# A change to a kernel

A Trainium2 kernel in Tile. Each change is traced through the code before it is run; then its result is given, and at the end why.

## The inputs

From the reference program:

~~~python
D_MODEL = 1024
BATCH = 1
SEQ = 256
DEPTH = 1
DEC_BATCH = 1
DEC_SEQ = 2048
PAST_LEN = 128
GLA_HEADS = 4
GLA_WIDTH = D_MODEL // 2
GLA_DV = GLA_WIDTH // GLA_HEADS
GLA_DK = GLA_DV // 2
GLA_KWIDTH = GLA_HEADS * GLA_DK
GLA_GATE_RANK = 16
GLA_GATE_TAU = 16.0
GLA_CHUNK = 64
SGU_HEADS = 4
SGU_WIDTH = D_MODEL // 4
SGU_HEAD_DIM = SGU_WIDTH // SGU_HEADS
SGU_CHUNK = 128
POOL_WINDOWS = (2, 4, 8, 16)
POOL_GROUPS = len(POOL_WINDOWS)
POOL_WIDTH = D_MODEL // 4
POOL_GROUP_DIM = POOL_WIDTH // POOL_GROUPS
MIX_WIDTH = GLA_WIDTH + SGU_WIDTH + POOL_WIDTH
D_FF = ((8 * D_MODEL // 3 + 127) // 128) * 128
EPS = 1e-6
IN_PARTS = (GLA_KWIDTH, GLA_KWIDTH, GLA_WIDTH, GLA_WIDTH, 2 * GLA_GATE_RANK,
            SGU_WIDTH, SGU_WIDTH, POOL_WIDTH)
IN_WIDTH = sum(IN_PARTS)
IN_SPLITS = tuple(int(s) for s in np.cumsum(IN_PARTS)[:-1])
kernel_name = "hybrid_gla_sgu_pool_encoder"
_first_inputs = setup_inputs
_narrow_inputs = setup_inputs
~~~

The reference program's inputs, by name, type and shape:

~~~text
x_prompt: float32 [1, 256, 1024]
x_sample: float32 [1, 2048, 1024]
norm1_g: float32 [1, 1024]
w_in: float32 [1, 1024, 2336]
gla_gate_w2: float32 [1, 2, 16, 256]
gla_gate_b: float32 [1, 2, 256]
gla_norm_g: float32 [1, 512]
sgu_ln_g: float32 [1, 256]
sgu_ln_b: float32 [1, 256]
sgu_w: float32 [1, 4, 128, 128]
sgu_b: float32 [1, 4, 128]
pool_w: float32 [1, 4, 64, 64]
pool_scale: float32 [1, 256]
w_o: float32 [1, 1024, 1024]
norm2_g: float32 [1, 1024]
w_ffn_in: float32 [1, 1024, 5632]
conv_w: float32 [1, 3, 2816]
conv_b: float32 [1, 2816]
w_ffn_out: float32 [1, 2816, 1024]
norm_f: float32 [1024]
~~~

## The kernel

This version passes the check below. Parts that the changes do not touch are left out, as marked.

~~~python
import heapq
from contextlib import ExitStack
import numpy as np
import concourse.bass as bass
import concourse.tile as tile
from concourse import mybir
from concourse._compat import with_exitstack
F32 = mybir.dt.float32
F32R = mybir.dt.float32r
U8 = mybir.dt.uint8
AF = mybir.ActivationFunctionType
ALU = mybir.AluOpType
PSUM = bass.MemoryType.PSUM
DRAM = bass.MemoryType.DRAM
P = 128
D = 1024
KD = D // P
S_SAMPLE = 2048
S_PROMPT = 256
T = S_SAMPLE + S_PROMPT
NT = T // P
DFF = 2816
NJ = DFF // P
EPS = 1e-6
# ... lines 25 to 32 stand in the diff
AB = dict(acc=2, sq=1, hh=2, rb=1)
HG = 6
PG = 1
HW1 = 656
EV = 0
# ... lines 38 to 44 stand in the diff
GD1 = (2, 2, 2, 2, 2, 2)
GF1 = (1, 1, 1, 2, 1, 4)
HP = (5, 3, 3, 3)
HL = (2, 2)
# ... lines 49 to 57 stand in the diff
C_MF = 384
C_MB = 512
C_CI = 640
# ... lines 61 to 66 left out
V_G2 = 16
V_NF = 24
V_SB = 32
# ... lines 70 to 83 stand in the diff
    def add(self, gen, delay=0):
        self.n += 1
        heapq.heappush(self.heap, (self.pos + delay, self.n, gen))
    def step(self):
        at, n, gen = heapq.heappop(self.heap)
        try:
            d = next(gen)
        except StopIteration:
            return
        heapq.heappush(self.heap, (max(at, self.pos) + d, n, gen))
    def tick(self):
        self.pos += 1
        while self.heap and self.heap[0][0] <= self.pos:
            self.step()
    def flush(self):
        while self.heap:
            self.step()
@with_exitstack
def trunk(ctx: ExitStack, tc: tile.TileContext, xT, wa, wb, gw2, gb, rows, wsT, plw, wo, w1, w2, vec, cst, yT):
# ... lines 103 to 109 stand in the diff
    def ps(name):
# ... lines 111 to 123 stand in the diff
    d_b = {(b, kk): dr.tile([P, 7, CW], F32, name=f"db{b}_{kk}") for b in range(1, len(BLOCKS)) for kk in range(4)}
    cs = const.tile([P, C_N], F32, name="cs")
    vc = const.tile([P, V_N], F32, name="vc")
# ... lines 127 to 137 left out
    def split(hi, lo, src, scale=None, eng=None):
        if scale is None:
            SC.activation(hi, src, AF.Copy)
            (eng or V).tensor_tensor(out=lo, in0=src, in1=hi.bitcast(F32), op=ALU.subtract)
        else:
            SC.activation(hi, src, AF.Copy, scale=scale)
            V.scalar_tensor_tensor(out=lo, in0=src, scalar=scale, in1=hi.bitcast(F32),
                                   op0=ALU.mult, op1=ALU.subtract)
    def mm3(out, lh, ll, rhs_h, rhs_l, first, last):
        TE.matmul(out, lh, rhs_h, start=first, stop=False)
        TE.matmul(out, lh, rhs_l, start=False, stop=False)
# ... lines 149 to 164 stand in the diff
        PAD = 8
        xs, post = {}, {}
        def load1(i):
            xt = xpool.tile([P, KD, P], F32, tag="xt", name="xt")
            SY.dma_start(out=xt, in_=xT[i])
            xs[i] = [xt]
        def prep1(i):
            xt = xs[i][0]
            xh = xpool.tile([P, KD, P], F32R, tag="xh", name="xh")
            xl = xpool.tile([P, KD, P], F32R, tag="xl", name="xl")
            if i:
                split(xh, xl, xt)
            else:
                for k in range(0, KD, 4):
                    split(xh[:, k:k + 4], xl[:, k:k + 4], xt[:, k:k + 4])
                    if not k:
                        yield
            sq = sp.tile([P, KD, P], F32, tag="sq", name="sq", bufs=1)
# ... lines 183 to 188 left out
        xs[0] = [xt]
        SY.dma_start(out=xt[:, 0:4], in_=xT[0][:, 0:4])
        SY.dma_start(out=vc, in_=vec)
        first = prep1(0)
        next(first)
        for k in range(KD):
            for c0, c1 in ((0, HW1), (HW1, W1C)):
                raw = rawt("rawa")
                SY.dma_start(out=raw[:, 0:c1 - c0], in_=wa[k][:, c0:c1])
                split(wh[k][:, 0, c0:c1], wh[k][:, 1, c0:c1], raw[:, 0:c1 - c0], vc[:, V_G1 + k:V_G1 + k + 1])
            if k == 0:
                SY.dma_start(out=xt[:, 4:8], in_=xT[0][:, 4:8])
                load1(1)
                next(first, None)
            if k == 1:
                next(prep1(1), None)
        SY.dma_start(out=cs, in_=cst)
# ... lines 206 to 209 left out
        zr = rawt("zr")[0:98]
        for r in range(3):
            SY.dma_start(out=zr[32 * r:32 * r + 32, 0:512], in_=gw2)
        SY.dma_start(out=zr[96:98, 0:512], in_=gb)
        zw = sp.tile([98, 512], F32R, name="zw", bufs=1)
        SC.activation(zw, zr[:, 0:512], AF.Copy)
        V.tensor_tensor(out=zw[32:64], in0=zr[32:64, 0:512], in1=zw[32:64].bitcast(F32), op=ALU.subtract)
        zl = sp.tile([98, 512], F32R, tag="qd", name="zl", bufs=1)
        V.tensor_tensor(out=zl[96:98], in0=zr[96:98, 0:512], in1=zw[96:98].bitcast(F32), op=ALU.subtract)
        SY.dma_start(out=zw[97:98].bitcast(F32), in_=zl[97:98].bitcast(F32))
# ... lines 220 to 228 stand in the diff
            GP.memset(t_[96:98].bitcast(F32), 1.0)
        def stat1(i):
            pss = ps("pss")
            TE.matmul(pss[:, 0:1], xs[i][2][:, 0], ones[:, 0:1], start=True, stop=True)
            ms = sp.tile([P, 1], F32, tag="ms", name="ms")
# ... lines 234 to 239 left out
        def main1(tiles):
            p1 = {i: sp.tile([P, W1C], F32, tag="p1", name="p1", bufs=3) for i in tiles}
            pm = {i: [(ps if n else pmt)(f"pm{g}") for g in range(3)] for n, i in enumerate(tiles)}
            def mm(i, k, g):
                xh, xl, _ = xs[i]
# ... lines 245 to 250 stand in the diff
                        for g in ((0, 1, 2) if i == 0 else (2, 0, 1)):
                            mm(i, k, g)
                    if k in (2, 5) and k // 3 < len(tiles):
                        stat1(tiles[k // 3])
                def end():
                    for n, i in enumerate(tiles):
                        for g in (2, 0, 1):
                            evac1(i, p1[i], pm[i], g)
                        pipe.add(post1(i, p1[i]), 2 + 8 * n)
# ... lines 260 to 273 left out
        def post1(i, p1):
# ... lines 275 to 295 left out
            e1 = sp.tile([P, 512], F32, tag="e1", name="e1", bufs=1)
# ... lines 297 to 333 left out
            qT = sp.tile([P, 512], F32, tag="qT", name="qT")
            kT = sp.tile([P, 512], F32, tag="kT", name="kT", bufs=1)
# ... lines 336 to 342 left out
            if not last_of:
                nx = sp.tile([P, 512], F32, tag="sx", name="sx")
            if first_of:
                SC.activation(nx[0:64], pu[0:64], AF.Copy)
            else:
# ... lines 348 to 350 left out
                                op=ALU.mult)
                GP.dma_start(out=d_e[i - 1], in_=sx)
                if nx is not None:
# ... lines 354 to 360 stand in the diff
                    TE.matmul(pa[:, h * P:(h + 1) * P], kT[64 * e:64 * e + 64, h * P:(h + 1) * P],
                              qT[64 * e:64 * e + 64, h * P:(h + 1) * P], start=True, stop=True)
                V.copy_predicated(h4(at), msk[:, e:e + 1].to_broadcast([P, 4, P]), h4(pa))
            at = sp.tile([P, 512], F32, tag="at", name="at", bufs=1)
            V.tensor_tensor(out=at, in0=a0, in1=a1, op=ALU.add)
# ... lines 366 to 369 left out
            os_ = sp.tile([P, 512], F32, tag="os", name="os", bufs=1)
# ... lines 371 to 386 left out
        def pool_tile(i, xp, first, last):
            W = 2 * PAD + P
            s2 = sp.tile([P, 2, W], F32, tag="s2", name="s2", bufs=1)
            s4 = sp.tile([P, 2, W], F32, tag="s4", name="s4", bufs=1)
# ... lines 391 to 398 left out
            for (r0, b, sw) in ((0, 0, s2[:, 0]), (64, 0, s4[:, 0]), (0, 1, s8), (64, 1, s16)):
# ... lines 400 to 406 left out
                V.scalar_tensor_tensor(out=dd[r, b], in0=sw[r, PAD:PAD + P], scalar=cs[r, C_IW + b:C_IW + b + 1],
                                       in1=xp[r, b, PAD:PAD + P], op0=ALU.mult, op1=ALU.subtract)
                if r0:
                    yield PG
            co = sp.tile([P, 2, 2, P], F32R, tag="co", name="co", bufs=1)
            split(co[:, 0], co[:, 1], dd)
            GP.dma_start(out=d_c[i], in_=co.bitcast(F32))
        def wo_prep(c):
            raw = rawt("rawo")
            rv = raw.rearrange("p (k n) -> p k n", k=KD)
            SY.dma_start(out=rv, in_=wo[c])
            yield 8
            V.tensor_tensor(out=rv, in0=rv, in1=vc[:, V_SO:V_SO + KD].rearrange("p (k e) -> p k e", e=1).to_broadcast([P, KD, P]),
                            op=ALU.mult)
            yield 8
            pf = ps("pf")
# ... lines 423 to 429 stand in the diff
            if 1 <= i < NT - 1:
                next(prep1(i + 1), None)
            if 2 <= i < 2 + KD:
                pipe.add(wo_prep(i - 2), 1)
            if i >= 12 and len(pre) < NRAW:
                k = len(pre)
                pre[k] = rawt("rawb")
                SY.dma_start(out=pre[k], in_=wb[k])
            if i == 0:
# ... lines 439 to 444 stand in the diff
        wp = w2p
        s2p = pool("s2", 2)
        sp2 = s2p
# ... lines 448 to 450 left out
        xs, ld = {}, {}
        ready = pipe.pos + 34
        def hold(d):
            return max(d, ready - pipe.pos)
        def load2(i):
            xt = xpool.tile([P, KD, P], F32, tag="xt", name="xt2")
            SY.dma_start(out=xt, in_=xT[i])
# ... lines 458 to 461 left out
            else:
                SY.dma_start(out=sl[64:128], in_=d_e[i][64:128])
# ... lines 464 to 505 left out
        def sgu2(i, pm, get, t0):
# ... lines 507 to 532 left out
            mh, ml = get()
# ... lines 534 to 537 left out
            hi, src = mh[:, 4:6, t0:t0 + P], pt[:, 0:256].rearrange("p (b t) -> p b t", t=P)
# ... lines 539 to 541 left out
        def gate2(i, pm, box, get, t0):
# ... lines 543 to 553 left out
            mh, ml = get()
# ... lines 555 to 558 left out
            hi, src = mh[:, 0:4, t0:t0 + P], pt.rearrange("p (b t) -> p b t", t=P)
            SC.activation(hi, src, AF.Copy)
            yield 1
            V.tensor_tensor(out=ml[:, 0:4, t0:t0 + P], in0=src, in1=hi.bitcast(F32), op=ALU.subtract)
        def pool2(i, get, t0):
            mh, ml = get()
            SY.dma_start(out=mh[:, 6:8, t0:t0 + P].bitcast(F32), in_=d_c[i][:, 0])
            SY.dma_start(out=ml[:, 6:8, t0:t0 + P].bitcast(F32), in_=d_c[i][:, 1])
            return
            yield
        def main2(i, n, get, t0):
            xh, xl = xs[i]
            box = {}
            pipe.add(gla2(i, box), 2)
            pm = [pmt(f"qm{g}") for g in range(2)]
            def mm(k, g):
                mm3(pm[g], xh[:, k], xl[:, k], wh[k][:, 0, g * 512:(g + 1) * 512], wh[k][:, 1, g * 512:(g + 1) * 512],
# ... lines 576 to 581 stand in the diff
                        if g and k + 3 < KD:
                            w2prep(k + 3)
                        mm(k, g)
                pipe.add(sgu2(i, pm[1], get, t0))
            else:
                for k in range(KD):
                    mm(k, 1)
                pipe.add(sgu2(i, pm[1], get, t0))
                for k in range(KD):
                    mm(k, 0)
# ... lines 592 to 611 stand in the diff
            for s, m in SUPERS[u]:
                SY.dma_start(out=xr[:, o:o + m], in_=xT[s:s + m, :, c].rearrange("i p t -> p i t"))
                o += m
            return xr
        def stat2(u, acc, alloc):
            pn = ps("pn2")
            for q in range(len(tiles_of[u])):
                o = q % 2 * P
                TE.matmul(pn[:, q:q + 1], acc[q // 2][:, o:o + P], ones[:, 0:1], start=True, stop=True)
            yield 1
            o = 0
            for s, m in SUPERS[u]:
# ... lines 624 to 626 left out
            for s, m in SUPERS[u]:
                GP.tensor_tensor(out=r2[:, s:s + m], in0=r2[:, s:s + m], in1=mhalf[:, 0:m], op=ALU.pow)
            yield 3
            if u < EARLY:
                hjobs.append(u)
                if len(hjobs) == 1:
                    hpipe.add(hmake(alloc))
        def hmake(alloc):
            while hjobs:
                u = hjobs[0]
                n = len(tiles_of[u]) * P
                for o in range(0, n, 256):
# ... lines 639 to 649 left out
                    for c in range(KD + 1):
                        if c < KD:
                            h[c] = alloc("hh")[:, 0:w]
                            SY.dma_start(out=h[c], in_=d_x[u][:, c, o:o + w])
                        if c:
# ... lines 655 to 657 left out
                            SY.dma_start(out=d_h[u][:, c - 1, o:o + w], in_=h.pop(c - 1))
                        yield HG
                hjobs.pop(0)
        def store(dst, src):
            SY.dma_start(out=dst, in_=src)
# ... lines 663 to 680 stand in the diff
            width = 256
            alloc = atmp if between else lambda name: box2["acc"].tile([P, 256], F32, tag=name, name=name, bufs=AB[name])
            acc = [alloc("acc") for _ in range(0, n, width)]
            def sums(c, xf):
                for a, o in zip(acc, range(0, n, width)):
                    w = min(width, n - o)
                    sq = alloc("sq") if c else a
                    SC.activation(sq[:, 0:w], xf[:, o:o + w], AF.Square)
                    yield 1
# ... lines 690 to 709 stand in the diff
                    opipe.add(store(d_x[u][:, c], xf), 1)
                    opipe.add(sums(c, xf), 2)
                else:
                    SY.dma_start(out=d_x[u][:, c], in_=xf)
                    for _ in sums(c, xf):
                        pass
            pipe.add(stat2(u, acc, alloc), 8)
        box2 = {}
        def order_of(runs):
            return [t for s, m in runs for t in reversed(range(s, s + m))]
        def getter(s):
            def get():
                if "o" not in box2:
# ... lines 723 to 728 stand in the diff
            return get
        seq = [(u, t) for u, ts in enumerate(tiles_of) for runs in (SUPERS[u],) for t in order_of(runs)]
        def wbload(k):
            pre[k] = rawt("rawb")
            SY.dma_start(out=pre[k], in_=wb[k])
        def w2prep(k):
            for cols in ((slice(512, 1024), slice(0, 512)) if k == 0 else (slice(0, 1024),)):
                split(wh[k][:, 0, cols], wh[k][:, 1, cols], pre[k][:, cols], vc[:, V_G1 + k:V_G1 + k + 1])
            if k + NRAW < KD:
                wbload(k + NRAW)
        for _ in load2(seq[0][1]):
# ... lines 740 to 744 left out
        SY.dma_start(out=ws, in_=wsT)
        SY.dma_start(out=rw, in_=rows.partition_broadcast(P))
        due = None
        for n, (u, i) in enumerate(seq):
            if n == 0 or seq[n - 1][0] != u:
                get = getter(u)
            if n == 1:
                ctx.enter_context(tc.manual_schedule(engines={getattr(mybir.EngineType, e) for e in MAN}))
            if n + 1 < len(seq):
                pipe.add(load2(seq[n + 1][1]))
            if due is not None:
                pipe.add(ahead2(due[0]), hold(3))
            if n + 1 == len(seq):
                pipe.add(pool2(i, get, tiles_of[u].index(i) * P), 2)
                pipe.add(ahead2(u), 4)
            main2(i, n, get, tiles_of[u].index(i) * P)
            if due is not None:
# ... lines 762 to 765 left out
        begun = pmt("pw")
        mh, ml = get()
        w = len(tiles_of[due[0]]) * P
# ... lines 769 to 779 stand in the diff
        fa = pool("fa", 1)
        def tmp(name):
            return fu.tile([P, CW], F32, tag="t", name=name, bufs=NT1)
        def xtmp(name):
            return ft.tile([P, 2, CW], F32, tag="x", name=name, bufs=NX)
        def atmp(name):
# ... lines 786 to 793 stand in the diff
                out.append((col, base, S, s0 - 1, s0 + n + 1))
                col += n + 2
            return col, out
        def load_cols(dst, segs, ks, src):
            for (col, base, S, lo, hi) in cols_of(segs)[1]:
                if lo < 0:
                    zero(dst[:, :, col:col + 1])
                if hi > S:
                    zero(dst[:, :, col + hi - 1 - lo:col + hi - lo])
                for u, runs in enumerate(SUPERS):
                    o = base
                    for s, m in runs:
                        a, e = max(lo, s * P - base, 0), min(hi, (s + m) * P - base, S)
                        if a < e:
                            SY.dma_start(out=dst[:, :, col + a - lo:col + e - lo],
                                         in_=src[u][:, ks, o - s * P + a:o - s * P + e])
# ... lines 810 to 812 left out
        def width_of(blk):
            return max(cols_of(segs)[0] for segs in blk)
# ... lines 815 to 826 left out
        def hprep(blk, box):
            w = box["w"] = width_of(blk)
            B = box["B"] = btiles()
            xs = {0: [load_pair(blk, q, 0, d_h) for q in range(2)]}
            yield 4
            xs[1] = [load_pair(blk, q, 1, d_h) for q in range(2)]
            yield box["wait"]
# ... lines 834 to 855 left out
        def bmake(bi):
            blk = BLOCKS[bi]
# ... lines 858 to 882 left out
            for kk in range(4):
# ... lines 884 to 898 left out
                for p, t in enumerate((x[0], x[1], y, z)):
                    m = 2 if p < 3 else 1
                    SY.dma_start(out=d_b[bi, kk][:, 2 * p:2 * p + m, 0:w], in_=t[:, 0:m])
                    yield BM[4]
        def bload(bi, box):
            w = box["w"] = width_of(BLOCKS[bi])
            B = box["B"] = btiles()
            got = {}
            def load(kk, p):
                m = 2 if p < 3 else 1
                got[kk, p] = xtmp("b")[:, 0:m, 0:w]
                SY.dma_start(out=got[kk, p], in_=d_b[bi, kk][:, 2 * p:2 * p + m, 0:w])
            for p, _ in PAIRS:
                load(0, p)
            yield box["wait"]
            for kk in range(4):
                for p, eng in PAIRS:
                    m = 2 if p < 3 else 1
                    hi, src = B[p][:, 0, 0:m, kk, 0:w], got.pop((kk, p))
                    SC.activation(hi, src, AF.Copy)
                    yield HL[0]
                    eng.tensor_tensor(out=B[p][:, 1, 0:m, kk, 0:w], in0=src, in1=hi.bitcast(F32), op=ALU.subtract)
                    yield HL[1]
# ... lines 922 to 974 stand in the diff
                next(ops, None)
        def lead(n, d):
            for _ in range(n):
                astep()
                yield d
        def ffn1(i, j, box, us):
            A, B, w = fw.pop(i), box["B"], box["w"]
            no = w - 2
            fast = j == NJ - 1
            def prod(bank, a, b, start):
                for kk in range(4):
                    st = start and kk == 0
                    o, ah, al, bh, bl = bank[:, 0:w], A[a][:, 0, kk], A[a][:, 1, kk], B[BP[b][0]][:, 0, BP[b][1], kk, 0:w], B[BP[b][0]][:, 1, BP[b][1], kk, 0:w]
                    TE.matmul(o, ah, bh, start=st, stop=False, skip_group_check=True)
# ... lines 989 to 998 stand in the diff
                V.tensor_tensor(out=out, in0=a, in1=b, op=ALU.add)
            cw = lambda e: vc[:, V_CW + e * NJ + j:V_CW + e * NJ + j + 1]
            out = us[j] = {}
            def gate(q, a, up, d):
                yield d[0]
                t0 = tmp("t0")[:, 0:no]
                SC.activation(t0, a[:, 1:1 + no], AF.Identity, scale=cw(1), bias=vc[:, V_CB + j:V_CB + j + 1])
                yield d[1]
                V.scalar_tensor_tensor(out=t0, in0=a[:, 0:no], scalar=cw(0), in1=t0, op0=ALU.mult, op1=ALU.add)
                V.scalar_tensor_tensor(out=t0, in0=a[:, 2:2 + no], scalar=cw(2), in1=t0, op0=ALU.mult, op1=ALU.add)
                yield d[2]
                SC.activation(t0, t0, AF.Silu)
                yield d[3]
                V.tensor_tensor(out=t0, in0=t0, in1=up[:, 1:1 + no], op=ALU.mult)
                yield d[4]
                uh = fu.tile([P, CW - 2], F32R, tag="uh", name="uh", bufs=2 * NU + 2)
                ul = fu.tile([P, CW - 2], F32R, tag="ul", name="ul", bufs=2 * NU + 2)
                SC.activation(uh[:, 0:no], t0, AF.Copy)
                yield d[5]
                V.tensor_tensor(out=ul[:, 0:no], in0=t0, in1=uh[:, 0:no].bitcast(F32), op=ALU.subtract)
                out[q] = uh, ul
            pA, pB, pC, pD = ps("fA")[:, 0:w], ps("fB")[:, 0:w], pmt("fC")[:, 0:w], ps("fD")[:, 0:w]
            prod(pA, "A11", "B11", True)
            e1 = tmp("e1")[:, 0:w]
            SC.activation(e1, pA, AF.Copy)
            prod(pB, "S2", "T2", True)
            e6 = tmp("e6")[:, 0:w]
            add(e6, pB, e1)
            prod(pC, "S1", "T1", True)
            add(e1, pC, e6)
            prod(pD, "S3", "T3", True)
            u3 = tmp("u3")[:, 0:w]
# ... lines 1031 to 1039 stand in the diff
        def loadw2(job):
            j0, n, c, t = job
            gr[job] = fu.tile([P, NU, P], F32, tag="rg", name="rg", bufs=NRG)[:, 0:n]
            SY.dma_start(out=gr[job], in_=w2[c][:, j0:j0 + n])
        def prepw2(job):
            rv, n = gr.pop(job), job[1]
            gh = fu.tile([P, NU, P], F32R, tag="gh", name="gh", bufs=2)
            gl = fu.tile([P, NU, P], F32R, tag="gl", name="gl", bufs=2)
            gw[job] = gh, gl
            SC.activation(gh[:, 0:n], rv, AF.Copy)
            yield 2
            V.tensor_tensor(out=gl[:, 0:n], in0=rv, in1=gh[:, 0:n].bitcast(F32), op=ALU.subtract)
        def before(jobs):
            yield 1
# ... lines 1054 to 1062 stand in the diff
        def sqadd(acc, src, no, g=None):
            if acc[1]:
                s = atmp("sq")[:, 0:no]
                SC.activation(s, src, AF.Square)
                yield 2
                (GP if g is None else V).tensor_tensor(out=acc[0], in0=acc[0], in1=s, op=ALU.add)
            else:
                SC.activation(acc[0], src, AF.Square)
                acc[1] = True
            if g is not None:
                SC.activation(src, src, AF.Copy, scale=g)
        def ffn2(jobs, t, sel, xs, us, no, accs=None, scaled=False, late=False):
            j0, n, c, _ = jobs[t]
            gh, gl = gw.pop(jobs[t])
# ... lines 1077 to 1079 left out
                order = [o for o in order if o[1] < n - 1] + [o for o in order if o[1] == n - 1]
            for at, (q, k) in enumerate(order):
                x2 = xs[q]
# ... lines 1083 to 1089 stand in the diff
                bpipe.tick()
                if k < n - 1:
                    continue
                V.tensor_tensor(out=x2[:, c, 1:1 + no], in0=py[q][:, 0:no], in1=x2[:, c, 1:1 + no], op=ALU.add)
                if accs and not (scaled and q == 0 and c == KD - 1):
                    g = vc[:, V_NF + c:V_NF + c + 1] if scaled and q == 0 else None
                    pipe.add(sqadd(accs[q], x2[:, c, 1:1 + no], no, g), 3 if len(sel) > 1 else 1)
        def load2f(segs, q, w):
            x2 = fu.tile([P, KD, CW], F32, tag=f"x2{q}", name="x2")
# ... lines 1099 to 1103 left out
        def finish(blk, q, xs, no, acc, gaps, nxt=None):
            x2 = xs[q]
            yield gaps[0]
            starts = starts_of(no)
            pn = ps("pn")
            nb = len(starts)
            for b, c0 in enumerate(starts):
                TE.matmul(pn[:, b:b + 1], acc[:, c0:c0 + P], ones[:, 0:1], start=True, stop=True)
            yield gaps[1]
            r = ft.tile([P, 4], F32, tag="rt", name="rt", bufs=2)
            V.tensor_scalar(out=r[:, 0:nb], in0=pn[:, 0:nb], scalar1=1.0 / D, scalar2=EPS, op0=ALU.mult, op1=ALU.add)
            GP.tensor_tensor(out=r[:, 0:nb], in0=r[:, 0:nb], in1=mhalf[:, 0:nb], op=ALU.pow)
            yield gaps[2]
            dg = acc
            for b, c0 in enumerate(starts):
                n = min(P, no - b * P)
                SC.activation(dg[:, b * P:b * P + n], ident[:, P - n:P], AF.Copy, scale=r[:, b:b + 1])
            yield gaps[3]
            pr = ps("pr")
            TE.matmul(pr[:, 0:no], ones, dg[:, 0:no], start=True, stop=True)
            SC.activation(acc, pr[:, 0:no], AF.Copy)
            pr = acc
            for k in range(KD):
                yield gaps[4]
                V.scalar_tensor_tensor(out=x2[:, k, 1:1 + no], in0=x2[:, k, 1:1 + no], scalar=vc[:, V_NF + k:V_NF + k + 1],
                                       in1=pr[:, 0:no], op0=ALU.mult, op1=ALU.mult)
                if k % 4 == 3:
                    yield gaps[5]
                    for (col, base, S, lo, hi) in cols_of(blk[q])[1]:
                        SY.dma_start(out=yT[:, k - 3:k + 1, base + lo + 1:base + hi - 1], in_=x2[:, k - 3:k + 1, col + 1:col + hi - lo - 1])
            if nxt is not None:
# ... lines 1135 to 1141 stand in the diff
            sq, dg = atmp("sq")[:, 0:no], atmp("acc")[:, 0:no]
            pn, pm, pr = ps("pn"), ps("pm"), ps("pr")[:, 0:no]
            starts = starts_of(no)
            nb, k = len(starts), KD - 1
            SC.activation(sq, col(k), AF.Square)
            for b, c0 in enumerate(starts):
                TE.matmul(pn[:, b:b + 1], acc[:, c0:c0 + P], ones[:, 0:1], start=True, stop=True)
            r = ft.tile([P, 4], F32, tag="rt", name="rt", bufs=2)
            V.tensor_scalar(out=r[:, 0:nb], in0=pn[:, 0:nb], scalar1=1.0 / D, scalar2=EPS, op0=ALU.mult, op1=ALU.add)
            for b, c0 in enumerate(starts):
# ... lines 1152 to 1155 left out
            for b, c0 in enumerate(starts):
                n = min(P, no - b * P)
# ... lines 1158 to 1164 left out
            for ks, eng, src, dma in (((0, 1), V, pr, SY), ((2, 3), V, pr, SY), ((6, 7), GP, sq, SC), ((4, 5), V, pr, SY)):
                for k in ks:
                    eng.tensor_tensor(out=col(k), in0=col(k), in1=src, op=ALU.mult)
                for (c, base, S, lo, hi) in cols_of(blk[q])[1]:
# ... lines 1169 to 1176 stand in the diff
        bpipe = Pipe()
        out2(*due, between=pipe, begun=begun)
        box2["o"].release()
        box2["acc"].release()
        fu = pool("fu", 1)
        xs = {q: load2f(segs, q, box["w"]) for q, segs in enumerate(BLOCKS[0])}
        for bi, blk in enumerate(BLOCKS):
            final = bi == len(BLOCKS) - 1
            us = {}
            todo = list(range(NJ))
            no = box["w"] - 2
            nbox = {"wait": 34}
            for q, n in enumerate(PARTS):
                j0 = starts[q]
                lastq = q == len(PARTS) - 1
                sels = [(c, (0, 1)) for c in range(KD)]
                if lastq and final:
                    sels = [(c, (0, 1)) for c in range(2)] + [(c, (e,)) for e in (1, 0) for c in range(2, KD)]
                jobs = [(j0, n, c, t) for t, (c, _) in enumerate(sels)]
                while todo and todo[0] < min(j0 + n + 1, NJ):
                    j = todo.pop(0)
                    if j == NJ - 1 and not final:
                        pipe.add(bload(bi + 1, nbox))
                    if j == min(j0 + n, NJ - 1):
                        pipe.add(before(jobs))
                    ffn1(bi * NJ + j, j, box, us)
                if q == 1 and not final:
                    bpipe.add(bmake(bi + 1))
                accs = [[atmp("acc")[:, 0:no], False] for _ in range(2)] if lastq else None
                if lastq:
                    bpipe.flush()
                for t, (c, sel) in enumerate(sels):
                    ffn2(jobs, t, sel if t or not lastq else (1, 0), xs, us, no, accs, final, lastq and not t)
                    if lastq and final and c == KD - 1 and sel == (1,):
                        pipe.add(finish(blk, 1, xs, no, accs[1][0], FF))
            if final:
                pipe.flush()
                last_norm(blk, 0, xs, no, accs[0][0])
            else:
                nx = {}
# ... lines 1217 to 1223 stand in the diff
def _consts():
    c = np.zeros((P, C_N), np.float32)
    t = np.arange(P)
# ... lines 1227 to 1234 left out
    for half in range(2):
        rows = slice(64 * half, 64 * half + 64)
        for b in range(2):
            w = int(win[half, b])
            h = w // 2
            c[rows, C_IW + b] = 1.0 / w
            for u in range(8):
                left = min(u, h) + h
                right = h + min(h, 8 - u)
# ... lines 1244 to 1246 left out
def kernel(**inputs):
# ... lines 1248 to 1270 left out
    wo = np.ascontiguousarray(g["w_o"][0].reshape(KD, P, KD, P).transpose(2, 1, 0, 3))
    w1 = np.ascontiguousarray(g["w_ffn_in"][0].reshape(KD, P, 2, NJ, P).transpose(3, 1, 2, 0, 4))
# ... lines 1273 to 1290 left out
~~~

## The check

Each version is built for the chip and then run in the instruction-level simulator with its race detector on. The run must end, and the outputs must be finite and agree with the reference within bounds. A version can fail by a data race, a semaphore race, a deadlock, NaN or inf, wrong values, a read of memory that it has not written, or a refusal by the build. The simulator fills memory that was never written with NaN and refuses most reads of bytes that still belong to an earlier tile. Tile gives a tile its slot at its first write; tiles of one tag take their slots in the order in which the code first writes them, while other ready work may be reordered; a deadlock over slots is found when the kernel is built.

## Change 1, to the kernel above

~~~diff
--- before.py
+++ after.py
@@ -25,8 +25,7 @@
 W1C = 1312
 W2C = 1024
 NRAW = 4
-NAO = 10
-NSR = 3
+NAO = 7
 NT1 = 6
 NRG = 3
 NX = 4
@@ -38,7 +37,7 @@
 TX = (4, 0, 3, 1)
 PA = 8
 S2 = (8, 2, 1)
-FG = (11, 3, 6, 13, 5, 2)
+FG = (6, 3, 4, 8, 2, 1)
 FF = (4, 2, 4, 3, 2, 0)
 GD0 = (2, 2, 2, 5, 2, 2)
 GF0 = (0, 1, 1, 2, 1, 1)
@@ -49,9 +48,9 @@
 BM = (12, 9, 1, 6, 3)
 MAN = ("DVE", "Activation", "Pool", "SP")
 G1 = (0, 512, 896, 1312)
-PARTS = (4, 3, 3, 4, 4, 4)
+PARTS = (3, 3, 3, 3, 3, 2, 2, 3)
 NU = max(PARTS)
-CW = 292
+CW = 388
 C_ID = 0
 C_TF = 128
 C_TB = 256
@@ -70,14 +69,16 @@
 V_CW = 36
 V_CB = V_CW + 3 * NJ
 V_N = V_CB + NJ
-CH = 288
+CH = 384
 BLOCKS = [
-    [[(0, S_SAMPLE, t, CH)], [(0, S_SAMPLE, t + CH, CH)]] for t in (S_SAMPLE - 2 * CH, S_SAMPLE - 4 * CH, S_SAMPLE - 6 * CH)
+    [[(0, S_SAMPLE, t + CH, CH)], [(0, S_SAMPLE, t, CH)]] for t in (S_SAMPLE - 2 * CH, S_SAMPLE - 4 * CH)
 ] + [
-    [[(0, S_SAMPLE, 32, CH)], [(0, S_SAMPLE, 0, 32), (S_SAMPLE, S_PROMPT, 0, S_PROMPT)]],
+    [[(0, S_SAMPLE, 128, CH)], [(0, S_SAMPLE, 0, 128), (S_SAMPLE, S_PROMPT, 0, S_PROMPT)]],
 ]
-SUPERS = (((13, 3),), ((10, 3),), ((6, 4),), ((2, 4),), ((0, 2), (16, 2)))
+SUPERS = (((13, 3),), ((9, 4),), ((6, 3),), ((2, 4),), ((0, 2), (16, 2)))
 EARLY = 2
+NAMES = ("A11", "S2", "S1", "S3", "S4", "A12", "A22")
+NFIRST = 10
 class Pipe:
     def __init__(self):
         self.pos, self.n, self.heap = 0, 0, []
@@ -103,7 +104,6 @@
     nc = tc.nc
     V, SC, GP, TE, SY = nc.vector, nc.scalar, nc.gpsimd, nc.tensor, nc.sync
     const = ctx.enter_context(tc.tile_pool(name="const", bufs=1))
-    rawp = ctx.enter_context(tc.tile_pool(name="rawp", bufs=NRAW, side="right"))
     psp = ctx.enter_context(tc.tile_pool(name="psp", bufs=1, space=PSUM))
     dr = ctx.enter_context(tc.tile_pool(name="dr", bufs=1, space=DRAM))
     ctx.enter_context(tc.manual_schedule(engines={mybir.EngineType.PE}))
@@ -111,13 +111,14 @@
         return psp.tile([P, 512], F32, tag="ps", name=name, bufs=5)
     def pmt(name):
         return psp.tile([P, 512], F32, tag="pm", name=name, bufs=3)
-    def rawt(name):
-        return rawp.tile([P, 1024], F32, tag="raw", name=name)
+    def rawt(name, dt=F32):
+        return rawp.tile([P, 1024], dt, tag="raw", name=name)
     d_q = [dr.tile([P, 512], F32, name=f"dq{i}") for i in range(NT)]
     d_o = [dr.tile([P, 512], F32, name=f"do{i}") for i in range(NT)]
     d_e = [dr.tile([P, 512], F32, name=f"de{i}") for i in range(NT)]
     d_c = [dr.tile([P, 2, 2, P], F32, name=f"dc{i}") for i in range(NT)]
-    d_w = [dr.tile([P, KD, P], F32, name=f"dw{c}") for c in range(KD)]
+    d_w = [dr.tile([P, 2, KD, P], F32, name=f"dw{c}") for c in range(KD)]
+    d_a = [[dr.tile([P, 2, 4, P], F32, name=f"da{j}_{n}") for n in NAMES] for j in range(NJ)]
     tiles_of = [[i for s, n in runs for i in range(s, s + n)] for runs in SUPERS]
     d_x = [dr.tile([P, KD, len(ts) * P], F32, name=f"dx{u}") for u, ts in enumerate(tiles_of)]
     d_h = [dr.tile([P, KD, len(ts) * P], F32, name=f"dh{u}") for u, ts in enumerate(tiles_of[:EARLY])]
@@ -149,16 +150,43 @@
         TE.matmul(out, ll, rhs_h, start=False, stop=last)
     h4 = lambda t_: t_.rearrange("p (h d) -> p h d", h=4)
     v4 = lambda t_: t_.rearrange("p (h e d) -> p h e d", h=4, e=2)
-    pipe, hpipe, opipe, hjobs = Pipe(), Pipe(), Pipe(), []
+    pipe, hpipe, opipe, wpipe, hjobs = Pipe(), Pipe(), Pipe(), Pipe(), []
+    def begin(to, gen):
+        to.add(gen, next(gen))
+    def wprep(js, raws, work, gaps):
+        load, half = gaps
+        def store(j, n, k, t):
+            yield 2
+            SY.dma_start(out=d_a[j][NAMES.index(n)][:, :, k:k + 2], in_=t.bitcast(F32))
+        for j in js:
+            ra, ru = (raws(n).rearrange("p (k n) -> p k n", k=KD) for n in ("rawa", "rawu"))
+            SY.dma_start(out=ra, in_=w1[j][:, 0])
+            SY.dma_start(out=ru, in_=w1[j][:, 1])
+            yield load
+            tt = work.tile([P, 4, P], F32, tag="wt", name="wt", bufs=1)
+            a11, a12, a21, a22 = ra[:, 0:4], ra[:, 4:8], ru[:, 0:4], ru[:, 4:8]
+            for n, dst, a, b, o in (("A11", a11, None, None, None), ("S3", tt, a11, a21, ALU.subtract), ("S1", a21, a21, a22, ALU.add),
+                                    ("A22", a22, None, None, None), ("S2", a11, a21, a11, ALU.subtract),
+                                    ("S4", tt, a12, a11, ALU.subtract), ("A12", a12, None, None, None)):
+                if o is not None:
+                    GP.tensor_tensor(out=dst, in0=a, in1=b, op=o)
+                    yield 1
+                for k in (0, 2):
+                    t = work.tile([P, 2, 2, P], F32R, tag="wo", name="wo")
+                    split(t[:, 0], t[:, 1], dst[:, k:k + 2], eng=GP)
+                    begin(wpipe, store(j, n, k, t))
+                    yield half
     SC.preload_act_table_set("natural_log_exp_and_others")
     pre = {}
     def pool(name, bufs, side=None):
         return tc.alloc_tile_pool(name=name, bufs=bufs, side=side, reuse_waits="tile")
+    rawp = pool("rawp", NRAW)
     xpool = pool("xpool", 2)
     if True:
         w1p = pool("s1w", 1)
         wp = w1p
         s1p = pool("s1", 2, "right")
+        wk1 = pool("wk1", 3)
         sp = s1p
         wh = [wp.tile([P, 2, W1C], F32R, name=f"wk{k}") for k in range(KD)]
         XW = 16 + P
@@ -220,9 +248,8 @@
         pw = sp.tile([P, 2, P], F32, name="pw", bufs=1)
         SY.dma_start(out=pw, in_=plw)
         NZ = 2
-        af = [sp.tile([P, 512], F32, name=f"af{i}", bufs=1) for i in range(NZ)]
-        ab = [sp.tile([P, 512], F32, name=f"ab{i}", bufs=1) for i in range(NZ)]
-        for t_ in af + ab:
+        a0, a1 = (sp.tile([P, 512], F32, name=n, bufs=1) for n in ("af", "ab"))
+        for t_ in (a0, a1):
             GP.memset(t_, 0.0)
         lrs = [sp.tile([98, P], F32R, name=f"lrs{i}", bufs=1) for i in range(NZ)]
         for t_ in lrs:
@@ -245,6 +272,7 @@
                 c0, c1 = G1[g], G1[g + 1]
                 mm3(pm[i][g][:, 0:c1 - c0], xh[:, k], xl[:, k], wh[k][:, 0, c0:c1], wh[k][:, 1, c0:c1], k == 0, k == KD - 1)
                 pipe.tick()
+                wpipe.tick()
             if tiles[0] in (0, NT - 1):
                 for k in range(KD):
                     for i in tiles:
@@ -354,7 +382,6 @@
                     V.tensor_tensor(out=nx[0:64], in0=pu[0:64], in1=sx[0:64], op=ALU.add)
             state["sx"] = nx
             yield 4
-            a0, a1 = af[i % NZ], ab[i % NZ]
             for e, at in ((0, a0), (1, a1)):
                 pa = ps(f"pa{e}")
                 for h in range(4):
@@ -423,7 +450,13 @@
             for b in range(2):
                 TE.matmul(pf[:, b * P:(b + 1) * P], pw[:, b], rv[:, 6 + b], start=True, stop=True)
             SC.activation(raw[:, 6 * P:8 * P], pf[:, 0:2 * P], AF.Copy)
-            GP.dma_start(out=d_w[c], in_=rv)
+            yield 2
+            hi = rawt("rawh", F32R)
+            split(hi, raw.bitcast(F32R), raw)
+            yield 2
+            GP.dma_start(out=d_w[c][:, 0], in_=hi.bitcast(F32).rearrange("p (k n) -> p k n", k=KD))
+            GP.dma_start(out=d_w[c][:, 1], in_=rv)
+        wpipe.add(wprep(range(NFIRST), lambda n: wk1.tile([P, 1024], F32, tag=n, name=n, bufs=1), wk1, (8, 2)), 30)
         for i in range(NT):
             if i + 2 < NT:
                 load1(i + 2)
@@ -439,6 +472,8 @@
                 main1([0, 1])
             elif i > 1:
                 end1 = main1([i])
+        wpipe.flush()
+        wk1.release()
         w1p.release()
     if True:
         w2p = pool("s2w", 1)
@@ -576,6 +611,7 @@
                     k == 0, k == KD - 1)
                 hpipe.tick()
                 pipe.tick()
+                wpipe.tick()
             if n == 0:
                 for k in range(KD):
                     for g in (1, 0):
@@ -592,20 +628,9 @@
             pipe.add(gate2(i, pm[0], box, get, t0))
             if n + 1 < len(seq):
                 pipe.add(pool2(i, get, t0), hold(6))
-        def wo_load(u, c, a):
-            if u == len(SUPERS) - 1:
-                rv = box2["acc"].tile([P, 4, P], F32, tag="wr", name="wr", bufs=2)
-            else:
-                if a == 0:
-                    wx["raw", c] = rawt("rawo").rearrange("p (k n) -> p k n", k=KD)
-                rv = wx["raw", c][:, 4 * a:4 * a + 4]
-            wx["raw", c, a] = rv
-            SY.dma_start(out=rv, in_=d_w[c][:, 4 * a:4 * a + 4])
-        def wo_split(c, a):
-            if a == 0:
-                wx["h"] = box2["o"].tile([P, KD, P], F32R, tag="oh", name="oh")
-                wx["l"] = box2["o"].tile([P, KD, P], F32R, tag="ol", name="ol")
-            split(wx["h"][:, 4 * a:4 * a + 4], wx["l"][:, 4 * a:4 * a + 4], wx.pop(("raw", c, a)))
+        def wo_load(c, a):
+            wx[c, a] = t = box2["o"].tile([P, 2, 4, P], F32R, tag="ow", name="ow", bufs=4)
+            SY.dma_start(out=t.bitcast(F32), in_=d_w[c][:, :, 4 * a:4 * a + 4])
         def xr_load(u, c):
             xr = box2["o"].tile([P, 4, P], F32, tag="xr", name="xr")
             o = 0
@@ -663,18 +688,13 @@
             return
             yield
         wx = {}
-        def look(u):
-            return 1 if u == len(SUPERS) - 1 else 3
         def ahead2(u):
-            for c in range(look(u)):
+            for c in range(2):
                 for a in range(2):
-                    wo_load(u, c, a)
+                    wo_load(c, a)
             wx[0] = xr_load(u, 0)
-            yield 8
-            for a in range(2):
-                wo_split(0, a)
-                wo_load(u, look(u), a)
-                yield 2
+            return
+            yield
         def out2(u, get, between=None, begun=None):
             mh, ml = get()
             n = len(tiles_of[u]) * P
@@ -690,20 +710,21 @@
                     if c:
                         V.tensor_tensor(out=a[:, 0:w], in0=a[:, 0:w], in1=sq[:, 0:w], op=ALU.add)
             for c in range(KD):
-                oh, ol, xr = wx.pop("h"), wx.pop("l"), wx.pop(c)
+                ow, xr = [wx.pop((c, a)) for a in range(2)], wx.pop(c)
                 pw_ = pmt("pw") if c or not begun else begun
                 for k in range(KD):
                     if c or not begun or k < 4:
-                        mm3(pw_[:, 0:n], oh[:, k], ol[:, k], mh[:, k, 0:n], ml[:, k, 0:n], k == 0 and (c > 0 or not begun),
-                            k == (3 if begun and not c else KD - 1))
-                    if c + 1 < KD and k in (2, 4):
-                        wo_split(c + 1, k // 2 - 1)
-                        if c + 1 + look(u) < KD:
-                            wo_load(u, c + 1 + look(u), k // 2 - 1)
+                        mm3(pw_[:, 0:n], ow[k // 4][:, 0, k % 4], ow[k // 4][:, 1, k % 4], mh[:, k, 0:n], ml[:, k, 0:n],
+                            k == 0 and (c > 0 or not begun), k == (3 if begun and not c else KD - 1))
+                    if c and k == 1 and c + 1 < KD:
+                        wo_load(c + 1, 1)
+                    if k == 5 and c + 2 < KD:
+                        wo_load(c + 2, 0)
                     if c + 1 < KD and k == 6:
                         wx[c + 1] = xr_load(u, c + 1)
                     opipe.tick()
                     (pipe if between else hpipe).tick()
+                    wpipe.tick()
                 xf = xr.rearrange("p a t -> p (a t)")[:, 0:n]
                 V.tensor_tensor(out=xf, in0=pw_[:, 0:n], in1=xf, op=ALU.add)
                 if c + 1 < KD:
@@ -723,6 +744,8 @@
                     s1p.release()
                     box2["acc"] = pool("accp", 2, "right")
                     box2["o"] = pool("s2o", 2, "right")
+                    box2["wk"] = pool("wk2", 4, "right")
+                    wpipe.add(wprep(range(NFIRST, NJ), rawt, box2["wk"], (10, 2)))
                 if s not in box2:
                     box2[s] = tuple(box2["o"].tile([P, KD, 512], F32R, tag=f"m{a}", name=f"m{a}", bufs=1) for a in "hl")
                 return box2[s]
@@ -769,11 +792,14 @@
         for k, ticks in zip((6, 7, 4, 5), TX):
             for _ in range(ticks):
                 pipe.tick()
-            mm3(begun[:, 0:w], wx["h"][:, k], wx["l"][:, k], mh[:, k, 0:w], ml[:, k, 0:w], k == 6, False)
+            mm3(begun[:, 0:w], wx[0, 1][:, 0, k - 4], wx[0, 1][:, 1, k - 4], mh[:, k, 0:w], ml[:, k, 0:w], k == 6, False)
         pipe.flush()
+        wpipe.flush()
+        box2["wk"].release()
         s2p.release()
         w2p.release()
         xpool.release()
+        rawp.release()
     if True:
         fb = pool("fb", 1)
         ft = pool("ft", 1)
@@ -786,8 +812,6 @@
             if name in ("acc", "rb"):
                 return ft.tile([P, CW], F32, tag="ac", name=name, bufs=2)
             return ft.tile([P, CW], F32, tag="sq", name=name, bufs=2)
-        def begin(gen):
-            pipe.add(gen, next(gen))
         def cols_of(segs):
             col, out = 0, []
             for (base, S, s0, n) in segs:
@@ -922,53 +946,13 @@
                     if kk < 3:
                         load(kk + 1, p)
         fw = {}
-        rw1 = {}
-        def loadw1(i):
-            j = i % NJ
-            ra, ru = rawt("rawa").rearrange("p (k n) -> p k n", k=KD), rawt("rawu").rearrange("p (k n) -> p k n", k=KD)
-            SY.dma_start(out=ra, in_=w1[j][:, 0])
-            SY.dma_start(out=ru, in_=w1[j][:, 1])
-            rw1[i] = ra, ru
-        def comb(out, a, b, o):
-            if out is None:
-                out = fa.tile([P, 4, P], F32, tag="sr", name="sr", bufs=NSR)
-            GP.tensor_tensor(out=out, in0=a, in1=b, op=o)
-            return out
         def operands():
-            total = len(BLOCKS) * NJ
-            def s1_of(i):
-                ru = rw1[i][1]
-                return comb(None, ru[:, 0:4], ru[:, 4:8], ALU.add)
-            s1 = s1_of(0)
-            s2 = comb(None, s1, rw1[0][0][:, 0:4], ALU.subtract)
-            for i in range(total):
-                ra, ru = rw1.pop(i)
+            for i in range(len(BLOCKS) * NJ):
                 A = fw[i] = {}
-                def op(n, src, eng=None):
+                for e, n in enumerate(NAMES):
                     A[n] = fa.tile([P, 2, 4, P], F32R, tag="ao", name=n, bufs=NAO)
-                    split(A[n][:, 0], A[n][:, 1], src, eng=eng)
-                op("A11", ra[:, 0:4])
-                yield
-                op("S2", s2)
-                s3 = comb(None, ra[:, 0:4], ru[:, 0:4], ALU.subtract)
-                yield
-                op("S1", s1, GP)
-                s4 = comb(s2, ra[:, 4:8], s2, ALU.subtract)
-                yield
-                op("S3", s3, GP)
-                yield
-                op("S4", s4, GP)
-                yield
-                op("A12", ra[:, 4:8])
-                if i + 1 < total:
-                    s1 = s1_of(i + 1)
-                yield
-                op("A22", ru[:, 4:8])
-                if i + 1 < total:
-                    s2 = comb(None, s1, rw1[i + 1][0][:, 0:4], ALU.subtract)
-                if i + 2 < total:
-                    loadw1(i + 2)
-                yield
+                    SY.dma_start(out=A[n].bitcast(F32), in_=d_a[i % NJ][e])
+                    yield
         ops = operands()
         def astep(n=1):
             for _ in range(n):
@@ -989,10 +973,7 @@
                     TE.matmul(o, ah, bl, start=False, stop=False, skip_group_check=True)
                     TE.matmul(o, al, bh, start=False, stop=kk == 3, skip_group_check=True)
                     if kk == 0:
-                        if fast and a in ("A12", "A22"):
-                            pipe.add(lead(1, 0), 12)
-                        else:
-                            astep()
+                        astep()
                     pipe.tick()
                     hpipe.tick()
             def add(out, a, b):
@@ -1031,9 +1012,9 @@
             add(u3, pD, e1)
             prod(pB, "S4", "B22", True)
             add(e1, pB, e1)
-            begin(gate(1, e1, u3, GF1 if fast else GD1))
+            begin(pipe, gate(1, e1, u3, GF1 if fast else GD1))
             prod(pA, "A12", "B21", False)
-            begin(gate(0, pA, e6, GF0 if fast else GD0))
+            begin(pipe, gate(0, pA, e6, GF0 if fast else GD0))
             prod(pD, "A22", "T4", False)
             add(e6, pD, e6)
         gr, gw = {}, {}
@@ -1054,9 +1035,9 @@
             loadw2(jobs[0])
             loadw2(jobs[1])
             yield 12
-            begin(prepw2(jobs[0]))
+            begin(pipe, prepw2(jobs[0]))
             yield 5
-            begin(prepw2(jobs[1]))
+            begin(pipe, prepw2(jobs[1]))
             yield 2
             loadw2(jobs[2])
             loadw2(jobs[3])
@@ -1083,7 +1064,7 @@
                 uh, ul = us[j0 + k][q]
                 mm3(py[q][:, 0:no], gh[:, k], gl[:, k], uh[:, 0:no], ul[:, 0:no], k == 0, k == n - 1)
                 if at == 0 and 1 <= t and t + 1 < len(jobs):
-                    begin(prepw2(jobs[t + 1]))
+                    begin(pipe, prepw2(jobs[t + 1]))
                 if at == 2 and 1 <= t and t + 3 < len(jobs):
                     loadw2(jobs[t + 3])
                 pipe.tick()
@@ -1135,7 +1116,7 @@
                 yield 8
                 nxt()
         def starts_of(no):
-            return list(range(0, no - P + 1, P)) + [no - P]
+            return list(range(0, no - P + 1, P)) + [no - P] * (no % P > 0)
         def last_norm(blk, q, xs, no, acc):
             x2 = xs[q]
             col = lambda k: x2[:, k, 1:1 + no]
@@ -1169,8 +1150,6 @@
                     dma.dma_start(out=yT[:, ks[0]:ks[-1] + 1, base + lo + 1:base + hi - 1], in_=x2[:, ks[0]:ks[-1] + 1, c + 1:c + hi - lo - 1])
         starts = [sum(PARTS[:q]) for q in range(len(PARTS))]
         box = {"wait": 6}
-        loadw1(0)
-        loadw1(1)
         pipe.add(hprep(BLOCKS[0], box), 1)
         pipe.add(lead(NAO - 1, 5), 8)
         hpipe.flush()
@@ -1217,7 +1196,7 @@
                 for q in range(2):
                     def nxt(q=q, nx=nx, segs=BLOCKS[bi + 1][q], w=nbox["w"]):
                         nx[q] = load2f(segs, q, w)
-                    pipe.add(finish(blk, q, xs, no, accs[q][0], FG, nxt), 2 + 32 * q)
+                    pipe.add(finish(blk, q, xs, no, accs[q][0], FG, nxt), 2 + 26 * q)
                 xs, box = nx, nbox
         for p_ in (fu, fa, ft, fb):
             p_.release()
~~~

### Trace

1. Hunks in order.
 - Constants: NAO 10→7, NSR dropped, FG shortened, PARTS now (3,3,3,3,3,2,2,3), so NU=3, and CW 292→388.
 - CH=384 gives three BLOCKS. SUPERS is regrouped, and NAMES and NFIRST are new.
 - `rawp` becomes a stack pool. `rawt` takes a dtype, `d_w` gains a hi/lo axis, and `d_a` is new.
 - `wprep` and `wpipe` are new, `begin` takes a pipe, and pool `wk1` is new.
 - `af`/`ab` are single tiles now. `wo_prep` stores hi, through `rawh`, and lo, from `raw`.
 - `wpipe.tick()` goes into main1, main2 and out2, with flushes and releases at the stage ends.
 - `wo_load`, `ahead2` and `out2` use tag `ow` (4 slots), and `wk2` is new.
 - `loadw1` and `comb` go. `operands` is a plain DMA from `d_a`, and the delayed `lead(1, 0)` goes.
 - `starts_of` drops a duplicate start, and the second finish delay becomes 26.

2. Combinations in `wprep`. S3 = a11−a21 into tt, S1 = a21+a22 in place, S2 = S1−a11 into a11, and S4 = a12−S2 into tt. A11 is split before a11 is overwritten, and A22 reads an untouched a22. These equal the removed `comb` results. GP touches only SBUF here. The store index uses NAMES.index(n), and the load uses enumerate(NAMES), so the names agree.

3. Tag `wo` in wk1 has 3 slots. The store comes 2 ticks after the split, and the next half also comes 2 or 3 ticks later, so at most two tiles await a store. In a flush `begin` uses the fixed pos, so each store is popped before the next half. Tag `wt` is first written at S3, after the previous j's S4 readers were issued. Closed.

4. Pool stacks. Left: rawp, xpool, w1p, wk1, with wk1 and w1p released; later w2p and s2p, then s2p, w2p, xpool, rawp released. Right: s1p, then acc, o, wk, with wk, o, acc released. Both run last in, first out. After `rawp.release()` no printed line calls `rawt`.

5. Wo path. `split(hi, raw.bitcast(F32R), raw)`: SC reads raw into hi, then V writes raw−hi over raw elementwise. `d_w[c][:, 0]` gets hi and `[:, 1]` gets lo; `ow[..][:, 0]` and `[:, 1]` read the same halves. Slots: ahead2 fills (0,0),(0,1),(1,0),(1,1). Without `begun`, (2,0) at c=0, k=5 takes the slot of (0,0), read at k 0–3. (2,1) at c=1, k=1 then takes that of (0,1). The last are (7,0) at c=5 and (7,1) at c=6. No read lacks its load.

6. Rings in the feed-forward. Seven `ao` slots, and `lead(6, 5)` issues six tiles at ticks 8 to 33, inside out2's 64. Prod number p issues tile 6+p, which reuses the slot of tile p−1, whose prod is fully emitted. `fw.pop(i)` finds i, since A11 of i was issued at the previous trip's second prod. `uh` has 2·3+2=8 slots, and n+1=4 j's times 2 makes 8. No cyclic wait appears.

7. Ranges. Block 0 covers 1280..2047 with halo 1279 in tile 9; supers 0 and 1 hold tiles 9–15 and EARLY=2, so `d_h` has it. Block 1 covers 512..1279, and the last covers 0..511 and the prompt with width 130+258=388=CW. `starts_of(384)` gives 0, 128, 256; `starts_of(386)` adds 258. At most four columns are used in `r`.

8. `uh` in the last part. The fast gate(1) sets `out[1]` 10 ticks after its begin, and 8 pass in the two remaining prods. Gate(0) needs 7, and 4 pass. ffn2 starts with the four groups of k<2, so 4 ticks pass before k=2 is read, against 2 and 3 needed. Closed, though the margin shrank by two ticks.

9. `bmake` against `bload`. bpipe ticks from q=1 up to the last part were 16·(3+3+4+4)=224; now 16·(3+3+3+3+2+2)=256. The stores into `d_b` get more time than before.

10. `bload` against the next block: are the B tiles split before `prod` reads them? `pipe.add(bload(bi + 1, nbox))` is issued just before ffn1 for j=21. Call that tick 0. The first step runs at tick 1 and yields `box["wait"]`=34, so the splits start at tick 35. Each pair takes HL = 2+2 ticks, and four pairs (7 channels as 2+2+2+1) take 16 ticks per kk. Thus kk=0 starts at 35, kk=1 at 51, kk=2 at 67, kk=3 at 83, and the last subtraction is at tick 97.

11. Ticks before the next block's ffn1. ffn1 for j=21 has 7 prods of 4 kk, so 28. The last part's ffn2 has 8 columns times 2 q times n. Before, n=4 gave 64, so the next block began at 92; its first prod emitted kk=3 at 95, after B11's hi and lo if it lies in the first three pairs (activation and subtraction at 83/85, 87/89 or 91/93), and the second prod's kk=3 at 99 was past 97. Now n=3 gives 48, so the block begins at 76.

12. The new trip. `prod(pA, "A11", "B11", True)` emits kk=0 at 76, kk=1 at 77, kk=2 at 78, kk=3 at 79. The first kk=3 split of any pair comes at tick 83. The matmuls on `B[BP[b][0]][:, 0, BP[b][1], 3, 0:w]` and its lo half are emitted before the activation and subtraction that fill them. S2/T2 emits kk=3 at 83 and is at best on the edge.

13. Does anything close that gap? The non-final branch only adds two `finish` generators and sets `xs, box = nx, nbox`. It has no `pipe.flush()`, and the wait of 34 and HL are unchanged. Tile derives dependencies from program order, so a read emitted first gets no wait on a later write. The kk<3 writes already gave these tiles their slots. `btiles` is in left-out lines, but it is called anew per block, so kk=3 bytes are the former block's tile or never written.

14. Weighing. The weight preparation, Wo path, slots and ranges hold. The read of B at kk=3 is fixed by tick counts at the first block change, whatever the schedule. The forecast is a read of bytes this tile has not written; stale values passing as finite wrong output would be second, if `btiles` kept persistent storage.

Verdict before the run: it reads memory that it has not written, or goes out of bounds (chance of passing: 6 in 100).

### Result

The version read memory that it had not written, or went out of bounds.

~~~text
RuntimeError: Attempt to read data for sbuf tensor B0_14116 (id: 1941) accessed memory that's potentially conflicting with
  - B0_9370 (line 850, id: 1369)
~~~

## Trying a fix

Steps 10 to 13 found this: B0_14116 (id 1941) is the new block's tile, and its unsplit `kk` = 3 bytes still belong to B0_9370 (id 1369, line 850, likely in `btiles`). The splits must end before tick 76; shorter `HL` gaps keep them after the old block's reads.

~~~diff
--- before.py
+++ after.py
@@ -45,5 +45,5 @@
 GF1 = (1, 1, 1, 2, 1, 4)
 HP = (5, 3, 3, 3)
-HL = (2, 2)
+HL = (1, 1)
 BM = (12, 9, 1, 6, 3)
 MAN = ("DVE", "Activation", "Pool", "SP")
~~~

With two ticks per pair, `kk` = 3 starts at tick 59 and the last subtraction comes at 66, ten ticks before the next block reads. The first split stays at 35, after the old block's last matmul at 28, so no slot cycle appears. Counts of tiles and space are unchanged. The remaining risk is a second fault in later blocks or the final part, hidden so far, or another use of `HL` in left-out lines. Chance of passing: 85 in 100.

The patched version passed the check.

The run confirms that the fault is cured in the simulator, and that nothing behind it fails; the patched version was not run on a chip. The patch writes no wait or flush. It emits the splits ahead of the reads, so that Tile makes the reads wait for them, and that order still rests on tick counts alone. It gives up the two-tick spacing between `bload`'s steps. It did not test either `HL` gap alone. "must end before tick 76" is too strict: `kk` = 3 is first read at 79. The "last matmul at 28" is inexact too: the old block's last matmul on the `B` tiles is emitted at 27, and its `ffn2` matmuls, which do not read them, go on to 75. Line 850 as `btiles` rests on left-out lines.

## Why change 1 failed

The rule is the checker's: most reads of bytes that still belong to an earlier tile are refused, and this matmul's read was. Before the change the last part's 64 ticks put the reads behind the splits by tick count alone, with no flush.

On a chip (not run) the matmul would use the former operand's values: nothing waits for a write emitted after the read. The numbers would be wrong.

The trace in hindsight. The forecast was right, and by the real cause. Steps 10 to 13 decided it.

Step 12 is false where it says S2/T2 "emits kk=3 at 83 and is at best on the edge". The lo half is written at 85 at the earliest, and `prod` reads hi and lo, so that read is also certainly early.

Step 1 is loose where it says the second finish delay "becomes 26": `2 + 26 * q` gives 28 ticks for q=1, against 34 before. Nothing in the failure rests on it.

The result settles step 13's doubt about `btiles`: the new block has a new tile over the old bytes. It also removes step 14's alternative of finite stale values. The patched version passes with the splits moved earlier and the weight preparation, Wo path, slots and ranges untouched, which agrees with step 14's weighing of those.

To carry over. When a change shortens a loop whose ticks drive a delayed producer, add up the ticks from the producer's start to the write of each piece, and compare them with the ticks to the first read of that same piece after the block change.
